# A change to a kernel

A Trainium2 kernel in raw Bass for eight cores. Each change is traced through the code before it is run; then its result is given, and at the end why.

## The inputs

From the reference program:

~~~python
D_MODEL = 1024
BATCH = 8
SEQ = 2048
DEPTH = 1
MEM_LEN = 256
RET_HEADS = 4
RET_DK = 256
RET_DV = 512
RET_CHUNK = 128
ROPE_BASE = 10000.0
DIFF_HEADS = 8
DIFF_D = 64
Q_BLOCK = 128
MEM_HEADS = 4
MEM_D = 256
D_FF = 2816
FFN_RES = 0.5
EPS = 1e-6
NEG = -1e30
N_BRANCH = 3
RET_QK_W = RET_HEADS * RET_DK
RET_V_W = RET_HEADS * RET_DV
DIFF_QK_W = DIFF_HEADS * 2 * DIFF_D
DIFF_V_W = DIFF_HEADS * 2 * DIFF_D
MEM_Q_W = MEM_HEADS * MEM_D
IN_SPLITS = (RET_QK_W, RET_QK_W, RET_V_W, RET_V_W, DIFF_QK_W, DIFF_QK_W, DIFF_V_W, MEM_Q_W, N_BRANCH * D_MODEL)
IN_WIDTH = sum(IN_SPLITS)
kernel_name = "hybrid_retention_diffattn_memory_macaron"
def setup_inputs(seed: int = 0) -> dict:
    key = jax.random.key(seed)
    ks = jax.random.split(key, 32)
    f32 = jnp.float32
    def normal(k, shape, scale):
        return jax.random.normal(k, shape, f32) * scale
    def gain(k, shape):
        return 1.0 + 0.02 * jax.random.normal(k, shape, f32)
    L = DEPTH
    start = jax.random.randint(ks[2], (BATCH, 1), 0, 1024)
    positions = (start + jnp.arange(SEQ)[None, :]).astype(jnp.int32)
    return {
        "x": normal(ks[0], (BATCH, SEQ, D_MODEL), 1.0),
        "mem": normal(ks[1], (BATCH, MEM_LEN, D_MODEL), 1.0),
        "positions": positions,
        "g_ffn1": gain(ks[3], (L, D_MODEL)),
        "w_ffn1_in": normal(ks[4], (L, D_MODEL, 2 * D_FF), D_MODEL ** -0.5),
        "w_ffn1_out": normal(ks[5], (L, D_FF, D_MODEL), D_FF ** -0.5),
        "g_mix": gain(ks[6], (L, D_MODEL)),
        "w_in": normal(ks[7], (L, D_MODEL, IN_WIDTH), D_MODEL ** -0.5),
        "g_diff_q": gain(ks[8], (L, DIFF_D)),
        "g_diff_k": gain(ks[9], (L, DIFF_D)),
        "lam_q1": normal(ks[10], (L, DIFF_D), 0.1),
        "lam_k1": normal(ks[11], (L, DIFF_D), 0.1),
        "lam_q2": normal(ks[12], (L, DIFF_D), 0.1),
        "lam_k2": normal(ks[13], (L, DIFF_D), 0.1),
        "g_diff_out": gain(ks[14], (L, 2 * DIFF_D)),
        "g_mem_q": gain(ks[15], (L, MEM_D)),
        "g_mem_k": gain(ks[16], (L, MEM_D)),
        "g_mem": gain(ks[17], (L, D_MODEL)),
        "w_mem_kv": normal(ks[18], (L, D_MODEL, 2 * MEM_Q_W), D_MODEL ** -0.5),
        "w_br_ret": normal(ks[19], (L, RET_V_W, D_MODEL), RET_V_W ** -0.5),
        "w_br_diff": normal(ks[20], (L, DIFF_V_W, D_MODEL), DIFF_V_W ** -0.5),
        "w_br_mem": normal(ks[21], (L, MEM_Q_W, D_MODEL), MEM_Q_W ** -0.5),
        "w_o": normal(ks[22], (L, D_MODEL, D_MODEL), D_MODEL ** -0.5),
        "g_ffn2": gain(ks[23], (L, D_MODEL)),
        "w_ffn2_in": normal(ks[24], (L, D_MODEL, 2 * D_FF), D_MODEL ** -0.5),
        "w_ffn2_out": normal(ks[25], (L, D_FF, D_MODEL), D_FF ** -0.5),
    }
~~~

## The kernel

This version passes the check below. Parts that the changes do not touch are left out, as marked.

~~~python
import math
from contextlib import ExitStack
import numpy as np
import ml_dtypes
import concourse.bass as bass
import concourse.mybir as mybir
from concourse.bass_utils import run_bass_kernel_spmd
F32 = mybir.dt.float32
BF16 = mybir.dt.bfloat16
I32 = mybir.dt.int32
AF = mybir.ActivationFunctionType
ALU = mybir.AluOpType
S = 2048
D = 1024
KC = 8
DFF = 2816
NT = 4
TT = 512
EPS = 1e-6
NCORES = 8
LAM_INIT = 0.8 - 0.6 * math.exp(0.0)
GAMMA = [1.0 - 2.0 ** (-5.0 - h) for h in range(4)]
# ... lines 23 to 27 left out
OFF_DQ, OFF_DK, OFF_DV, OFF_MQ, OFF_GT = 6144, 7168, 8192, 9216, 10240
# ... lines 29 to 31 left out
CB_ID, CB_O1024, CB_BD64, CB_O256, CB_ONE, CB_TRI, CB_N = 0, 128, 256, 384, 512, 640, 768
# ... lines 33 to 35 left out
    def __init__(self, name, rng=None, bank=False):
# ... lines 37 to 39 left out
        self.rng = rng
        self.bank = bank
        self.under = []
        self.claimed = rng is None
# ... lines 44 to 46 left out
class Op:
    __slots__ = ("eng", "fn", "reads", "writes", "cost", "lat", "sig", "fuse", "tab", "dma")
    def __init__(self, eng, fn, reads, writes, cost, lat=0.0, signal=True, fuse=True, tab=None, dma=None):
        self.eng, self.fn, self.reads, self.writes = eng, fn, reads, writes
        self.cost, self.lat, self.sig, self.fuse, self.tab, self.dma = cost, lat, signal, fuse, tab, dma
class Prog:
    SEM_LAT = 0.06
    def __init__(self, nc, es):
# ... lines 55 to 57 left out
        self.sems = [es.enter_context(nc.semaphore("s_" + n)) for n in ENG_NAMES]
        self.dma_sem_ids = {}
        for q in ("sp", "pool"):
            ids = []
            for i in range(NDMA_SEM):
                ids.append(len(self.sems))
                self.sems.append(es.enter_context(nc.semaphore(f"d_{q}{i}")))
# ... lines 65 to 75 left out
    def buf(self, name, rng=None, bank=False):
# ... lines 77 to 84 left out
    def _need(self, ename, tok):
# ... lines 86 to 91 left out
        assert val <= self.count[sid], f"wait for unsignalled token {tok} (count {self.count[sid]})"
        sn = self.snap.get(tok)
        if sn is not None:
            for i in range(self.nclk):
                if sn[i] > c[i]:
                    c[i] = sn[i]
        if c[sid] < val:
            c[sid] = val
        return True
    def _deps(self, ename, reads, writes):
# ... lines 102 to 107 stand in the diff
                deps.extend(t for t in b.readers if t[0] != me)
        for b in writes:
            if b.last_w is not None:
                deps.append(b.last_w)
            deps.extend(b.readers)
            if not b.claimed:
                for o in b.under:
                    if o.claimed:
                        if o.last_w is not None:
# ... lines 117 to 181 left out
        need = [tok for tok in deps if self._need(eng, tok)]
        fused = None
        if need and op.fuse and eng in ("act", "dve"):
# ... lines 185 to 224 left out
class Sched:
# ... lines 226 to 229 left out
        self.flags = set()
    def spawn(self, gen, prio):
        st = [prio, self.seq, gen, None]
        self.seq += 1
        self.live.append(st)
        self._step(st)
# ... lines 236 to 241 left out
    def run(self):
        P = self.P
# ... lines 244 to 270 left out
    def get(self):
        free = [i for i in self.ids if i not in self.held]
        i = free[0]
        self.held.add(i)
        self.ids.remove(i)
        self.ids.append(i)
        return i
    def put(self, i):
        self.held.discard(i)
# ... lines 280 to 282 left out
        self.plan, self.src, self.where = [], {}, {}
# ... lines 284 to 286 left out
    def add(self, tag, ap, n):
        self.plan.append(tag)
        self.src[tag] = (ap, n)
# ... lines 290 to 299 left out
    def take(self, tag):
        k = self.where[tag]
        return self.tiles[k], self.bufs[k]
    def give(self, tag):
        self.avail.append(self.where.pop(tag))
        self.pump()
def build_program():
    nc = bass.Bass("TRN2", target_bir_lowering=False)
    es = ExitStack()
    with es:
# ... lines 310 to 325 left out
        lamv_d = din("lamv", [1, 384])
# ... lines 327 to 330 left out
        P = Prog(nc, es)
        sch = Sched(P)
        flags = sch.flags
# ... lines 334 to 341 left out
        def fixed(name, n, dt):
            return alloc(es, name, [128, n], dt)[0]
        class Lay:
            def __init__(self, base):
                self.base = base
            def __enter__(self):
                self.st = ExitStack()
                self.st.__enter__()
                cursor[0] = region0[0]
                if self.base > region0[0]:
                    self.pad(self.base - region0[0])
                assert cursor[0] == self.base
                return self
            def __exit__(self, *a):
                self.st.__exit__(None, None, None)
                cursor[0] = self.base
                return False
            def pad(self, n):
                alloc(self.st, f"pad{len(P.ranged)}_{cursor[0]}", [128, n // 4], F32)
            def one(self, name, n, dt, parts=1):
                t, a = alloc(self.st, name, [128, n], dt)
                step = size_of([128, n], dt) // parts
                bs = [P.buf(f"{name}.{i}", (a + i * step, a + (i + 1) * step)) for i in range(parts)]
                return t, (bs[0] if parts == 1 else bs)
            def many(self, name, k, n, dt):
                both = [self.one(f"{name}{i}", n, dt) for i in range(k)]
                return [b[0] for b in both], [b[1] for b in both]
# ... lines 369 to 381 stand in the diff
        wts = [fixed(f"wbuf{i}", 4096, BF16) for i in range(4)]
        b_const = Buf("const")
        b_cbf = Buf("cbf")
        b_eps = Buf("eps")
        b_cret = Buf("cret")
        b_lam = Buf("lam")
        b_gdo = Buf("gdo")
# ... lines 389 to 391 left out
        dssb = [Buf(f"dss{i}") for i in range(4)]
        drcb = [Buf(f"drc{i}") for i in range(4)]
        hTb = [[Buf(f"hT{t}_{k}") for k in range(KC)] for t in range(NT)]
        W = Weights(P, wts, [Buf(f"wbuf{i}") for i in range(4)])
        nsq_s, nrs_s = Slots(range(2)), Slots(range(2))
        def hs(t, k):
            return hT[:, t * 4096 + k * 512:t * 4096 + (k + 1) * 512]
        def hcol(t, k, c):
            return hT[:, t * 4096 + k * 512 + c * 128:t * 4096 + k * 512 + (c + 1) * 128]
        base = cursor[0]
        region0[0] = base
        XB, YB = base, base + 66560
        SB = YB + 32768
        with Lay(XB) as L:
            xT, xTb = L.one("xT", NT * KC * TT, F32, NT * KC)
        with Lay(XB) as L:
            RT, RTb = L.one("RT", NT * 16 * TT, BF16, NT * 4)
        with Lay(XB) as L:
            MO, MOb = L.one("MO", NT * 8 * TT, BF16, NT)
# ... lines 411 to 416 stand in the diff
        with Lay(YB) as L:
            Y, Yb = L.one("Ysum", NT * 8 * TT, BF16, NT * 8)
        with Lay(YB) as L:
            cosT, cosb = L.one("cosT", S, F32, NT)
            sinT, sinb = L.one("sinT", S, F32, NT)
            qr, qrb, kr, krb, kT, kTb, sgt, sgtb = [], [], [], [], [], [], [], []
            for i in range(2):
                for lst, bl, nm, n, dt in ((qr, qrb, "qr", 1024, BF16), (kr, krb, "kr", 1024, BF16),
                                           (kT, kTb, "kT", 1024, BF16), (sgt, sgtb, "sgt", 512, F32)):
                    t_, b_ = L.one(f"{nm}{i}", n, dt)
# ... lines 427 to 437 left out
        with Lay(SB) as L:
            vR, vRb = [], []
            for i in range(2):
                t_, b_ = L.one(f"vR{i}", 4 * TT, BF16, 4)
# ... lines 442 to 444 left out
            for i in range(2):
                t_, b_ = L.one(f"sgR{i}", 4 * TT, BF16, 4)
# ... lines 447 to 453 left out
        with Lay(SB) as L:
# ... lines 455 to 459 left out
            gsb, gsbb = L.many("gsb", 2, TT, F32)
            mqn, mqnb = L.many("mqn", 2, 2 * TT, BF16)
            EM, EMb = L.many("EM", 4, TT, BF16)
        with Lay(SB) as L:
            dq, dqb, dk, dkb = [], [], [], []
            for i in range(2):
                t_, b_ = L.one(f"dq{i}", S, BF16, 4)
                dq.append(t_)
                dqb.append(b_)
                t_, b_ = L.one(f"dk{i}", S, BF16, 4)
                dk.append(t_)
# ... lines 471 to 478 stand in the diff
                dO.append(t_)
                dOb.append(b_)
        pw = [es.enter_context(nc.psum_tensor(f"pw{i}", [128, 1024], F32)) for i in range(4)]
        bkb = [Buf(f"bank{i}", bank=True) for i in range(8)]
        banks_held = set()
        def bk(i):
            return pw[i // 2][:, (i % 2) * 512:(i % 2) * 512 + 512]
        def pool_of(*ids):
            return Slots(ids, banks_held)
        identb = cbf[:, CB_ID:CB_ID + 128]
        ones_d = cbf[:, CB_O1024:CB_O1024 + 128]
        bd64 = cbf[:, CB_BD64:CB_BD64 + 128]
        ones256 = cbf[:, CB_O256:CB_O256 + 128]
        ones1 = cbf[:, CB_ONE:CB_ONE + 128]
        tri = cbf[:, CB_TRI:CB_TRI + 128]
        def mm(out, lhsT, rhs, start, stop, reads, writes, n, sig=None, group=True):
            kw = {} if group else {"skip_group_check": True}
            return Op("pe", lambda e: e.matmul(out, lhsT=lhsT, rhs=rhs, start=start, stop=stop, **kw),
                      reads, writes, max(n, 140) / 2400.0 + 0.003, 0.17, signal=stop if sig is None else sig)
# ... lines 498 to 500 left out
        def act(out, in_, func, reads, writes, n, **kw):
            ptr = sum(not isinstance(kw.get(k, 0.0), (int, float)) for k in ("bias", "scale"))
            c = 0.10 + n / 1200.0 + 0.093 * ptr + (0.19 if "accum_out" in kw else 0.0)
            return Op("act", lambda e: e.activation(out=out, in_=in_, func=func, **kw), reads, writes, c, 0.08,
                      fuse=("accum_out" not in kw), tab=TABS.get(func))
        def stt(out, in0, scalar, in1, op0, op1, reads, writes, n, **kw):
            return Op("dve", lambda e: e.scalar_tensor_tensor(out=out, in0=in0, scalar=scalar, in1=in1, op0=op0, op1=op1,
                                                              **kw), reads, writes, 0.16 + n / 960.0,
                      fuse=("accum_out" not in kw))
        def tt(out, in0, in1, op, reads, writes, n, fast=False, eng="dve"):
            c = 0.16 + n / (1920.0 if fast else 960.0)
            if eng == "pool":
                c = 0.2 + n / 500.0
            return Op(eng, lambda e: e.tensor_tensor(out=out, in0=in0, in1=in1, op=op), reads, writes, c)
        def ts(out, in0, s1, s2, op0, op1, reads, writes, n, fast=False):
            c = 0.16 + n / (1920.0 if fast else 960.0)
            if op1 is None:
                return Op("dve", lambda e: e.tensor_scalar(out=out, in0=in0, scalar1=s1, scalar2=None, op0=op0),
                          reads, writes, c)
            return Op("dve", lambda e: e.tensor_scalar(out=out, in0=in0, scalar1=s1, scalar2=s2, op0=op0, op1=op1),
                      reads, writes, c)
        def cp(out, in_, reads, writes, n, fast=False):
            return Op("dve", lambda e: e.tensor_copy(out=out, in_=in_), reads, writes,
                      0.16 + n / (1920.0 if fast else 960.0))
        def spdma(out, in_, reads, writes, nbytes):
            return Op("sp", lambda e: e.dma_start(out=out, in_=in_), reads, writes, 0.35, dma=nbytes / 190e3)
        def flag(f):
            return lambda: f in flags
        def plan_ffn(tag, wa, wb):
            for b in range(11):
                W.add((tag, "a", b), wa[b], 4096)
                if b % 2 == 1 or b == 10:
                    W.add((tag, "b", b // 2), wb[b // 2][:, 0:(4096 if b < 10 else 2048)], 4096 if b < 10 else 2048)
        def win_blk(c0):
# ... lines 535 to 542 stand in the diff
        for h in range(4):
            W.add(("rqk", h), win_d[h], 4096)
            W.add(("rv", h), win_blk(OFF_RV + h * 512), 4096)
            W.add(("rg", h), win_blk(OFF_RG + h * 512), 4096)
        plan_merge("mr", wbr_d, 4, 0)
        for i in range(4):
            W.add(("mkv", i), wkv_d[i], 4096)
        for i in range(2):
            W.add(("mq", i), win_blk(OFF_MQ + i * 512), 4096)
# ... lines 552 to 559 stand in the diff
        plan_ffn("f2", w2a_d, w2b_d)
        def wv(t, k, n=512):
            return t[:, k * n:(k + 1) * n]
        ms_pool = pool_of(7)
        def norm(xap, xb, t, gcol, done):
# ... lines 565 to 587 left out
        def ffn(tag, xap, xb, after):
# ... lines 589 to 597 left out
            def add(o, t, c, last):
                yield stt(xap(t, c), bk(o), 0.5, xap(t, c), ALU.mult, ALU.add, [bkb[o], xb(t, c)], [xb(t, c)], TT)
                f_out.put(o)
                if last:
                    flags.add((tag, "xc", t, c))
            def outp(pb, t, us, keys):
                wt, wb = W.take((tag, "b", pb))
# ... lines 605 to 633 left out
            for b in range(11):
                wt, wb = W.take((tag, "a", b))
# ... lines 636 to 664 left out
        def x2(t, k):
            src, o = (x2l, t) if t < 2 else (x2h, t - 2)
# ... lines 667 to 670 left out
        def load_consts():
            yield Op("dve", lambda e: e.memset(epsc[:, :], EPS), [], [b_eps], 0.1)
            yield Op("dve", lambda e: e.memset(onec[:, :], 1.0), [], [b_eps], 0.1)
            for t in range(NT):
                parts = 4 if t == 0 else 2
                n = KC // parts
                for i in range(parts):
                    if t == 0 and i == 1:
                        yield spdma(cbf[:, :], cbf_d[:, :], [], [b_cbf], 200000)
                        yield spdma(pvec[:, :], pvec_d[:, :], [], [b_const], 32768)
                    sl = slice(i * n * TT, (i + 1) * n * TT)
                    yield spdma(xT[:, t * 4096 + i * n * TT:t * 4096 + (i + 1) * n * TT], x_d[t][:, sl], [],
                                [x1b(t, k) for k in range(i * n, i * n + n)], n << 18)
                sch.spawn(norm(lambda k, t=t: x1(t, k), lambda k, t=t: x1b(t, k), t, PV_GFFN1, ("f1", "h", t)), 3)
# ... lines 685 to 691 stand in the diff
                yield tt(lamt[:, :], lamv[:, i * 128:i * 128 + 64], lamv[:, i * 128 + 64:i * 128 + 128], ALU.mult,
                         [lamvb], [lamtb], 64)
                yield Op("dve", lambda e, i=i: e.reduce_sum(out=lcol[:, i:i + 1], in_=lamt[:, :],
                                                            axis=mybir.AxisListType.X), [lamtb], [b_lam], 0.2)
# ... lines 696 to 702 stand in the diff
                ang, ta, tb, kf = rp[0], rp[1], rp[2], rp[3]
                ki = kf[:, :].bitcast(I32)
                yield ts(ang[:, :], posi[:, :], pvec[:, PV_INV:PV_INV + 1], None, ALU.mult, None, [posb, b_const],
                         [rpb[0]], TT)
                for which, dst, db in ((0, sinT, sinb), (1, cosT, cosb)):
                    if which == 1:
                        yield ts(ang[:, :], ang[:, :], math.pi / 2.0, None, ALU.add, None, [rpb[0]], [rpb[0]], TT, True)
                    yield ts(ki, ang[:, :], 1.0 / TWO_PI, None, ALU.mult, None, [rpb[0]], [rpb[3]], TT, True)
                    yield stt(ta[:, :], ki, -CW1, ang[:, :], ALU.mult, ALU.add, [rpb[3], rpb[0]], [rpb[1]], TT)
# ... lines 712 to 816 left out
        def r_tail(o, u, h, t, pp, c):
# ... lines 818 to 831 left out
            pb = bk(b).bitcast(BF16)
# ... lines 833 to 840 left out
        def r_core():
            st_pool = pool_of(5, 6)
            for h in range(4):
                for t in range(NT):
# ... lines 845 to 852 left out
                    for c in range(4):
# ... lines 854 to 877 left out
                        if n < 15:
# ... lines 879 to 882 left out
                            for dc in range(2):
                                j = ((n + 1) % 2) * 2 + dc
                                yield act(stbf[j][:, :], bk(st[dc]), AF.Copy, [bkb[st[dc]]], [stbfb[j]], TT,
                                          scale=float(GAMMA[h] ** (128.0 * (n + 1 - 8))))
                        yield flag(("rg", u, c))
                        sch.spawn(r_tail(o, u, h, t, pp, c), 1)
                    if t == 3:
                        for b in st:
                            st_pool.put(b)
# ... lines 892 to 903 stand in the diff
                    yield tt(yap, bk(z), gsb[i][:, :], ALU.mult, [bkb[z], gsbb[i]], [yb], TT)
                    banks.put(z)
                else:
                    yield tt(gsb[i][:, :], bk(z), gsb[i][:, :], ALU.mult, [bkb[z], gsbb[i]], [gsbb[i]], TT)
                    banks.put(z)
                    yield tt(yap, yap, gsb[i][:, :], ALU.add, [yb, gsbb[i]], [yb], TT)
                gsb_s.put(i)
                flags.add((tag, t, c))
            cpb = 8 // nw
            for wi in range(nw):
                wt, wb = W.take((tag, "w", wi))
                gi = wi * 2 // nw
                gt, gb = W.take((tag, "g", gi))
                for t in range(NT):
                    if wi == 0 and wait is not None:
# ... lines 919 to 929 stand in the diff
                            o = k * cpb * 128 + cc * 128
# ... lines 931 to 936 stand in the diff
        mk_pool = pool_of(3, 4, 5, 6, 7)
        mqn_s, EM_s, rlm_s = Slots(range(2)), Slots(range(4)), Slots(range(1))
        def m_load():
            yield spdma(memT[:, :], mem_d[:, :], [], [memTb], 1 << 20)
            flags.add("memT")
        def m_kv():
# ... lines 943 to 945 left out
            for k in range(KC):
# ... lines 947 to 950 left out
                yield mm(bk(m)[:, c256], ones_d, nsq[i][:, c256], k == 0, k == KC - 1, [nsqb[i], b_cbf], [bkb[m]], 256,
                         sig=True)
# ... lines 953 to 963 left out
            for blk in range(2):
                wt, wb = W.take(("mkv", blk))
# ... lines 966 to 997 left out
            for vb in range(2):
                wt, wb = W.take(("mkv", 2 + vb))
# ... lines 1000 to 1064 left out
        def m_proj(banks):
            for t in range(NT):
                for hm in range(4):
                    wt, wb = W.take(("mq", hm // 2))
# ... lines 1069 to 1081 left out
        d_main = pool_of(6, 7)
        qraw_s, dn_s, dO_s = Slots(range(2)), Slots(range(2)), Slots(range(2))
        def d_qk(b, which, h, t):
            pp = h % 2
            yield qraw_s.free
            r = qraw_s.get()
            yield cp(qraw[r][:, :], bk(b), [bkb[b]], [qrawb[r]], TT)
            d_main.put(b)
            yield nsq_s.free
            i = nsq_s.get()
            yield tt(nsq[i][:, :], qraw[r][:, :], qraw[r][:, :], ALU.mult, [qrawb[r]], [nsqb[i]], TT, eng="pool")
            yield d_main.free
            m = d_main.get()
            yield mm(bk(m), bd64, nsq[i][:, :], True, True, [nsqb[i], b_cbf], [bkb[m]], TT)
            nsq_s.put(i)
            yield nrs_s.free
            j = nrs_s.get()
            yield act(nrs[j][:, :], bk(m), AF.Ln, [bkb[m], b_eps], [nrsb[j]], TT, bias=epsc[:, 0:1])
            d_main.put(m)
            yield act(nrs[j][:, :], nrs[j][:, :], AF.Exp, [nrsb[j]], [nrsb[j]], TT, scale=-0.5)
            dst, db, g = (dq[pp], dqb[pp], PV_GDQ) if which == 0 else (dk[pp], dkb[pp], PV_GDK)
            yield stt(dst[:, t * TT:(t + 1) * TT], qraw[r][:, :], pvec[:, g:g + 1], nrs[j][:, :], ALU.mult, ALU.mult,
                      [qrawb[r], nrsb[j], b_const], [db[t]], TT)
            nrs_s.put(j)
            qraw_s.put(r)
            flags.add(("dqk", h, t, which))
        def d_vev(b, g, c):
            v4 = Vd[g][:, :].rearrange("p (c h e) -> p c h e", c=16, h=4)
# ... lines 1110 to 1143 stand in the diff
            yield lambda: all(i not in banks_held for i in range(6))
            for i in range(6):
                banks_held.add(i)
            for n, (h, qt, p) in enumerate(pairs):
                pp, w = h % 2, n % 2
                if p == 0:
                    yield lambda: all(("dqk", h, t, c) in flags for t in range(qt // 2 + 1) for c in range(2))
                diag = p == qt
                for kk in range(2):
                    kt = 2 * p + kk
                    q0 = 128 if (diag and kk == 1) else 0
                    for m in range(2):
                        pr = slice(m * 64, (m + 1) * 64)
                        o = pw[w][:, m * 512 + kk * 256 + q0:m * 512 + kk * 256 + 256]
                        yield mm(o, dk[pp][pr, kt * 128:(kt + 1) * 128], dq[pp][pr, qt * 256 + q0:qt * 256 + 256], kk == 0,
                                 True, [dkb[pp][kt // 4], dqb[pp][qt // 2]], [bkb[2 * w + m]], (256 - q0) // 2,
                                 sig=(kk == 1 or diag), group=False)
                yield lambda: pv_done[0] >= n - 1
                s3 = pw[w][:, :].rearrange("p (m c q) -> p m c q", m=2, c=2)
                e3 = ET[w][:, :].rearrange("p (m c q) -> p m c q", m=2, c=2)
                rd = [bkb[2 * w], bkb[2 * w + 1]]
                if not diag:
                    yield act(ET[w][:, :], pw[w][:, :], AF.Exp, rd, [ETb[w]], 1024, scale=0.125)
                else:
                    yield act(e3[:, :, 0, :], s3[:, :, 0, :], AF.Exp, rd, [ETb[w]], 512, scale=0.125)
                    yield act(e3[:, :, 1, 128:256], s3[:, :, 1, 128:256], AF.Exp, rd, [ETb[w]], 256, scale=0.125)
                    t3 = tri.rearrange("p (o q) -> p o q", o=1).broadcast_to([128, 2, 128])
                    for kk in range(2):
                        blk = e3[:, :, kk, kk * 128:(kk + 1) * 128]
                        yield tt(blk, blk, t3, ALU.mult, [ETb[w], b_cbf], [ETb[w]], 256, True)
                s_done[0] = n + 1
        def d_out():
            tile = None
            for n, (h, qt, p) in enumerate(pairs):
                w = n % 2
                if p == 0:
                    yield lambda: o_free[0] >= h * 8 + qt
                    g, hl = h // 4, h % 4
                    v4 = Vd[g][:, :].rearrange("p (c h e) -> p c h e", c=16, h=4)
                yield lambda: s_done[0] > n
                e3 = ET[w][:, :].rearrange("p (m c q) -> p m c q", m=2, c=2)
                diag = p == qt
                for kk in range(2):
                    kt = 2 * p + kk
                    yield lambda: ("dv", g, kt) in flags
                    for q in range(2):
                        if diag and kk == 1 and q == 0:
                            continue
                        for m in range(2):
                            first = kt == 0 and m == 0
                            last = diag and kk == q
                            yield mm(bk(4 + q)[:, m * 129:(m + 1) * 129], e3[:, m, kk, q * 128:(q + 1) * 128],
                                     v4[:, kt, hl, 0:129], first, last, [ETb[w], Vdb[g]], [bkb[4 + q]], 129,
                                     sig=(m == 1), group=False)
                pv_done[0] = n + 1
                if diag:
                    if qt % 2 == 0:
                        yield dO_s.free
                        tile = dO_s.get()
                    sch.spawn(d_tail(h, qt, tile), 0)
                    if qt == 7:
# ... lines 1205 to 1242 stand in the diff
            pb = bk(b).bitcast(BF16)
# ... lines 1244 to 1251 stand in the diff
            def add(o, t, c):
                yield tt(x2(t, c), bk(o), x2(t, c), ALU.add, [bkb[o], x2b(t, c)], [x2b(t, c)], TT)
                banks.put(o)
                if c == 7:
                    sch.spawn(norm(lambda k: x2(t, k), lambda k: x2b(t, k), t, PV_GFFN2, ("f2", "h", t)), 2)
            for t in range(NT):
                for c in range(8):
                    wt, wb = W.take(("wo", c // 4))
                    yield banks.free
                    o = banks.get()
                    yield lambda: ("md", t, 7) in flags
                    for k in range(KC):
                        q = k * 512 + (c % 4) * 128
                        yield mm(bk(o), wt[:, q:q + 128], Y[:, (t * 8 + k) * TT:(t * 8 + k + 1) * TT], k == 0, k == KC - 1,
                                 [wb, Yb[t * 8 + k]], [bkb[o]], TT)
                    sch.spawn(add(o, t, c), 1)
# ... lines 1268 to 1273 stand in the diff
        outb = Buf("out")
        def after2(t):
            src = x2l if t < 2 else x2h
            for half in range(2):
                sl = slice(half * 2048, half * 2048 + 2048)
                o = (t % 2) * 4096 + half * 2048
                yield lambda: all(("f2", "xc", t, c) in flags for c in range(half * 4, half * 4 + 4))
                yield spdma(out_d[t][:, sl], src[:, o:o + 2048], [x2b(t, k) for k in range(half * 4, half * 4 + 4)],
                            [outb], 1 << 20)
        def main():
# ... lines 1284 to 1293 left out
            yield from merge("mm", lambda t, k: (MO[:, (t * 8 + k) * TT:(t * 8 + k + 1) * TT], MOb[t]), 8, 2, 2, g_banks,
                             lambda t: (lambda: all(("mo", t, hm) in flags for hm in range(4))))
            yield lambda: not banks_held
            sch.spawn(d_score(), 2)
            sch.spawn(d_out(), 1)
            yield from d_proj()
            yield lambda: all(("dif", t, h) in flags for t in range(4) for h in range(8))
            for i in range(6):
# ... lines 1302 to 1309 stand in the diff
            yield from ffn("f2", x2, x2b, after2)
        def m_first():
            yield flag(("rcore", 15))
            yield from m_load()
            yield lambda: ("mkv", 3) in W.where
            yield from m_kv()
            flags.add("mkv")
# ... lines 1317 to 1332 left out
def _consts():
    cret = np.zeros((128, 512), dtype=np.float32)
    idx = np.arange(128, dtype=np.float64)
    for h in range(4):
        g = GAMMA[h]
        keep = (idx[None, :] >= idx[:, None]).astype(np.float64)
        cret[:, h * 128:(h + 1) * 128] = keep * (g ** (-idx - 1.0))[:, None] / 16.0
    cbf = np.zeros((128, CB_N), dtype=np.float32)
    cbf[:, CB_ID:CB_ID + 128] = np.eye(128)
    cbf[:, CB_O1024:CB_O1024 + 128] = 1.0 / 1024.0
    cbf[0:64, CB_BD64:CB_BD64 + 64] = 1.0 / 64.0
    cbf[64:128, CB_BD64 + 64:CB_BD64 + 128] = 1.0 / 64.0
    cbf[:, CB_O256:CB_O256 + 128] = 1.0 / 256.0
    cbf[:, CB_ONE:CB_ONE + 128] = 1.0
    cbf[:, CB_TRI:CB_TRI + 128] = (idx[None, :] >= idx[:, None]).astype(np.float32)
    return cret, cbf.astype(ml_dtypes.bfloat16)
def _pvec(inp):
    pv = np.zeros((128, 64), dtype=np.float32)
    def fm(v):
        return np.ascontiguousarray(np.asarray(v, dtype=np.float32).reshape(-1, 128).T)
    pv[:, PV_GFFN1:PV_GFFN1 + 8] = fm(inp["g_ffn1"][0])
    pv[:, PV_GMIX:PV_GMIX + 8] = fm(inp["g_mix"][0])
    pv[:, PV_GFFN2:PV_GFFN2 + 8] = fm(inp["g_ffn2"][0])
    pv[:, PV_GMEM:PV_GMEM + 8] = fm(inp["g_mem"][0])
    pv[:, PV_GDQ] = np.tile(np.asarray(inp["g_diff_q"][0], dtype=np.float32), 2)
    pv[:, PV_GDK] = np.tile(np.asarray(inp["g_diff_k"][0], dtype=np.float32), 2)
    pv[:, PV_GMQ:PV_GMQ + 2] = fm(inp["g_mem_q"][0])
    pv[:, PV_GMK:PV_GMK + 2] = fm(inp["g_mem_k"][0])
    idx = np.arange(128, dtype=np.float64)
# ... lines 1362 to 1378 left out
def make_in_maps(inp, ncores=NCORES):
    cret, cbf = _consts()
    ffn_cols = [np.concatenate([_span(b * 256, 256), _span(DFF + b * 256, 256)]) for b in range(11)]
    half = [_span(i * 512, 512) for i in range(2)]
# ... lines 1383 to 1424 left out
    return np.stack(outs, axis=0)
~~~

## The check

Each version is built for the chip and then run in the instruction-level simulator with its race detector on. The run must end, and the outputs must be finite and agree with the reference within bounds. A version can fail by a data race, a semaphore race, a deadlock, NaN or inf, wrong values, a read of memory that it has not written, or a refusal by the build. The simulator fills memory that was never written with NaN and refuses most reads of bytes that still belong to an earlier tile.

## Change 1, to the kernel above

~~~diff
--- before.py
+++ after.py
@@ -102,6 +102,7 @@
         deps = []
         me = self.eid[ename]
         for b in reads:
+            assert b.claimed or b.rng is None, b.name
             if b.last_w is not None:
                 deps.append(b.last_w)
             if b.bank:
@@ -369,13 +370,13 @@
         pvec = fixed("pvec_sb", 64, F32)
         cbf = fixed("cbf_sb", CB_N, BF16)
         cret = fixed("cret_sb", 512, F32)
-        gdo = fixed("gdo_sb", 128, F32)
+        gdo = fixed("gdo_sb", 1, F32)
         epsc = fixed("epsc", 1, F32)
         onec = fixed("onec", 1, F32)
         lcol = fixed("lcol", 4, F32)
         ssq = fixed("ssq", 8, F32)
         dss = fixed("dss", 16, F32)
-        drc = fixed("drc", 16, F32)
+        drc = fixed("drc", 32, F32)
         nsq = [fixed(f"nsq{i}", TT, BF16) for i in range(2)]
         nrs = [fixed(f"nrs{i}", TT, F32) for i in range(2)]
         hT = fixed("hT", KC * S, BF16)
@@ -411,6 +412,9 @@
         with Lay(XB) as L:
             DIF, DIFb = L.one("DIF", NT * 8 * TT, BF16, NT * 8)
             Vd, Vdb = L.many("Vd", 2, 16 * 4 * 130, BF16)
+        with Lay(XB) as L:
+            L.pad(32768)
+            Gd, Gdb = L.one("Gd", 8 * TT, F32, 8)
         with Lay(XB) as L:
             x2h, x2hb = L.one("x2h", 2 * KC * TT, F32, 2 * KC)
             x2l, x2lb = L.one("x2l", 2 * KC * TT, F32, 2 * KC)
@@ -471,8 +475,12 @@
                 dkb.append(b_)
             qraw, qrawb = L.many("qraw", 2, TT, F32)
             dn, dnb = L.many("dn", 2, TT, BF16)
-            L.pad(4096)
             ET, ETb = L.many("ET", 2, 1024, BF16)
+            dU, dUb = [], []
+            for i in range(2):
+                t_, b_ = L.one(f"dU{i}", 4 * 258, F32, 2)
+                dU.append(t_)
+                dUb.append(b_)
             dO, dOb = [], []
             for i in range(2):
                 t_, b_ = L.one(f"dO{i}", TT, F32, 4)
@@ -535,8 +543,8 @@
             return win_d[c0 // 512]
         def plan_merge(tag, wsrc, nw, gate):
             for i in range(2):
+                W.add((tag, "g", i), win_blk(OFF_GT + gate * 1024 + i * 512), 4096)
                 W.add((tag, "w", i * nw // 2), wsrc[i * nw // 2], 4096)
-                W.add((tag, "g", i), win_blk(OFF_GT + gate * 1024 + i * 512), 4096)
                 if nw == 4:
                     W.add((tag, "w", i * 2 + 1), wsrc[i * 2 + 1], 4096)
         plan_ffn("f1", w1a_d, w1b_d)
@@ -552,8 +560,8 @@
         plan_merge("mm", wbm_d, 2, 2)
         for g in range(2):
             W.add(("dv", g), win_blk(OFF_DV + g * 512), 4096)
+            W.add(("dk", g), win_blk(OFF_DK + g * 512), 4096)
             W.add(("dq", g), win_blk(OFF_DQ + g * 512), 4096)
-            W.add(("dk", g), win_blk(OFF_DK + g * 512), 4096)
         plan_merge("md", wbd_d, 2, 1)
         for i in range(2):
             W.add(("wo", i), wo_d[i], 4096)
@@ -685,7 +693,7 @@
             flags.add(("f1", "x0"))
             yield spdma(cret[:, :], cret_d[:, :], [], [b_cret], 262144)
             yield spdma(lamv[:, :], lamv_d[0:1, :].broadcast_to([128, 384]), [], [lamvb], 200000)
-            yield spdma(gdo[:, :], lamv_d[0:1, 256:384].broadcast_to([128, 128]), [], [b_gdo], 65536)
+            yield spdma(gdo[:, :], lamv_d[0:1, 256:384].rearrange("a p -> p a"), [], [b_gdo], 512)
             sch.spawn(prep(), 6)
         def prep():
             for i in range(2):
@@ -696,7 +704,7 @@
             yield act(lcol[:, 0:2], lcol[:, 0:2], AF.Exp, [b_lam], [b_lam], 2)
             yield tt(lcol[:, 2:3], lcol[:, 1:2], lcol[:, 0:1], ALU.subtract, [b_lam], [b_lam], 1)
             yield ts(lcol[:, 2:3], lcol[:, 2:3], -LAM_INIT, None, ALU.add, None, [b_lam], [b_lam], 1)
-            yield ts(gdo[:, :], gdo[:, :], 1.0 - LAM_INIT, None, ALU.mult, None, [b_gdo], [b_gdo], 128)
+            yield ts(gdo[:, :], gdo[:, :], 1.0 - LAM_INIT, None, ALU.mult, None, [b_gdo], [b_gdo], 1)
             for t in range(NT):
                 tsl = slice(t * TT, (t + 1) * TT)
                 yield spdma(posi[:, :], pos_d[0:1, tsl].broadcast_to([128, TT]), [], [posb], 262144)
@@ -892,12 +900,20 @@
                     yield lambda: all(("rt", u, c) in flags for c in range(4))
                     flags.add(("rcore", u))
         gsb_s = Slots(range(2))
-        def merge(tag, src, nk, nw, bi, banks, wait):
+        def gate_mm(g, gt, gb, t, c):
+            for k in range(KC):
+                o = k * 512 + (c % 4) * 128
+                yield mm(bk(g), gt[:, o:o + 128], hs(t, k), k == 0, k == KC - 1, [gb, hTb[t][k]], [bkb[g]], TT)
+        def merge(tag, src, nk, nw, bi, banks, wait, pre={}):
             def ev(z, g, t, c):
                 yield gsb_s.free
                 i = gsb_s.get()
-                yield act(gsb[i][:, :], bk(g), AF.Sigmoid, [bkb[g]], [gsbb[i]], TT)
-                banks.put(g)
+                if g is None:
+                    ap, b_ = pre[t, c]
+                    yield act(gsb[i][:, :], ap, AF.Sigmoid, [b_], [gsbb[i]], TT)
+                else:
+                    yield act(gsb[i][:, :], bk(g), AF.Sigmoid, [bkb[g]], [gsbb[i]], TT)
+                    banks.put(g)
                 yb = Yb[t * 8 + c]
                 yap = Y[:, (t * 8 + c) * TT:(t * 8 + c + 1) * TT]
                 if bi == 0:
@@ -919,11 +935,11 @@
                         yield wait(t)
                     for cc in range(cpb):
                         c = wi * cpb + cc
-                        yield banks.free
-                        g = banks.get()
-                        for k in range(KC):
-                            o = k * 512 + (c % 4) * 128
-                            yield mm(bk(g), gt[:, o:o + 128], hs(t, k), k == 0, k == KC - 1, [gb, hTb[t][k]], [bkb[g]], TT)
+                        g = None
+                        if (t, c) not in pre:
+                            yield banks.free
+                            g = banks.get()
+                            yield from gate_mm(g, gt, gb, t, c)
                         yield banks.free
                         z = banks.get()
                         for k in range(nk):
@@ -931,6 +947,7 @@
                             ap, b_ = src(t, k)
                             yield mm(bk(z), wt[:, o:o + 128], ap, k == 0, k == nk - 1, [wb, b_], [bkb[z]], TT)
                         sch.spawn(ev(z, g, t, c), 1)
+                flags.add((tag, "half", wi))
                 W.give((tag, "w", wi))
                 if wi * 2 % nw == nw - 2 or nw == 2:
                     W.give((tag, "g", gi))
@@ -1110,34 +1127,54 @@
             yield cp(v4[:, c, :, 0:128], bk(b).rearrange("p (h e) -> p h e", h=4), [bkb[b]], [Vdb[g]], TT)
             d_main.put(b)
             flags.add(("dv", g, c))
+        def d_v(g, first):
+            v4 = Vd[g][:, :].rearrange("p (c h e) -> p c h e", c=16, h=4)
+            yield Op("dve", lambda e, v4=v4: e.memset(v4[:, :, :, 128:130], 1.0), [], [Vdb[g]], 0.3)
+            for c in range(16):
+                if not first:
+                    yield lambda: s_done[0] >= 36 + c * 6
+                wt, wb = W.take(("dv", g))
+                yield d_main.free
+                b = d_main.get()
+                for k in range(KC):
+                    yield mm(bk(b), hcol(c // 4, k, c % 4), wv(wt, k), k == 0, k == KC - 1, [wb, hTb[c // 4][k]],
+                             [bkb[b]], TT)
+                sch.spawn(d_vev(b, g, c), 2)
+            W.give(("dv", g))
         def d_proj():
-            for g in range(2):
-                v4 = Vd[g][:, :].rearrange("p (c h e) -> p c h e", c=16, h=4)
-                yield Op("dve", lambda e, v4=v4: e.memset(v4[:, :, :, 128:130], 1.0), [], [Vdb[g]], 0.3)
-                wt, wb = W.take(("dv", g))
-                for c in range(16):
+            yield from d_v(0, True)
+            sch.spawn(d_v(1, False), 9)
+            for h in range(8):
+                g, hl = h // 4, h % 4
+                if h >= 2:
+                    yield flag(("datt", h - 2))
+                for i in range(8):
+                    t, which = i // 2, 1 - i % 2
+                    if h >= 1:
+                        yield lambda: s_done[0] >= (h - 1) * 36 + i * 4 - 4
+                    yield lambda: (("dq" if which == 0 else "dk"), g) in W.where
+                    wt, wb = W.take(("dq" if which == 0 else "dk", g))
                     yield d_main.free
                     b = d_main.get()
                     for k in range(KC):
-                        yield mm(bk(b), hcol(c // 4, k, c % 4), wv(wt, k), k == 0, k == KC - 1, [wb, hTb[c // 4][k]],
-                                 [bkb[b]], TT)
-                    sch.spawn(d_vev(b, g, c), 2)
-                W.give(("dv", g))
-                for hl in range(4):
-                    h = g * 4 + hl
-                    if h >= 2:
-                        yield flag(("datt", h - 2))
-                    for t in range(NT):
-                        for which in (1, 0):
-                            wt, wb = W.take(("dq" if which == 0 else "dk", g))
-                            yield d_main.free
-                            b = d_main.get()
-                            for k in range(KC):
-                                o = k * 512 + hl * 128
-                                yield mm(bk(b), wt[:, o:o + 128], hs(t, k), k == 0, k == KC - 1, [wb, hTb[t][k]], [bkb[b]], TT)
-                            sch.spawn(d_qk(b, which, h, t), 2)
-                W.give(("dq", g))
-                W.give(("dk", g))
+                        o = k * 512 + hl * 128
+                        yield mm(bk(b), wt[:, o:o + 128], hs(t, k), k == 0, k == KC - 1, [wb, hTb[t][k]], [bkb[b]], TT)
+                    sch.spawn(d_qk(b, which, h, t), 2)
+                if hl == 3:
+                    W.give(("dk", g))
+                    W.give(("dq", g))
+            yield lambda: s_done[0] >= 252
+            for i in range(8):
+                t, c = i // 2, i % 2
+                yield lambda: s_done[0] >= 254 + i * 4
+                gt, gb = W.take(("md", "g", 0))
+                yield d_main.free
+                b = d_main.get()
+                yield from gate_mm(b, gt, gb, t, c)
+                sch.spawn(d_gev(b, i), 2)
+        def d_gev(b, i):
+            yield cp(Gd[:, i * TT:(i + 1) * TT], bk(b), [bkb[b]], [Gdb[i]], TT)
+            d_main.put(b)
         pairs = [(h, qt, p) for h in range(8) for qt in range(8) for p in range(qt + 1)]
         s_done, pv_done, o_free = [0], [0], [0]
         def d_score():
@@ -1205,38 +1242,38 @@
                         flags.add(("datt", h))
         def d_tail(h, qt, tile):
             half = qt % 2
-            for q in range(2):
-                i = half * 2 + q
-                B = bk(4 + q)
-                r2 = drc[:, i * 4:i * 4 + 2]
-                rn = drc[:, i * 4 + 2:i * 4 + 3]
-                dcol = dO[tile][:, i * 128:(i + 1) * 128]
-                yield Op("dve", lambda e, r2=r2, B=B: e.reciprocal(out=r2, in_=B[:, 128:258:129]), [bkb[4 + q]], [drcb[i]], 0.2)
-                yield tt(rn, drc[:, i * 4 + 1:i * 4 + 2], lcol[:, 2:3], ALU.mult, [drcb[i], b_lam], [drcb[i]], 1)
-                yield ts(dcol, B[:, 0:128], drc[:, i * 4:i * 4 + 1], None, ALU.mult, None, [bkb[4 + q], drcb[i]],
-                         [dOb[tile][i]], 128)
-                yield stt(dcol, B[:, 129:257], rn, dcol, ALU.mult, ALU.add, [bkb[4 + q], drcb[i], dOb[tile][i]],
-                          [dOb[tile][i]], 128)
+            t = qt // 2
+            u = (h * 4 + t) % 4
+            raw = dU[u % 2]
+            rawb = dUb[u % 2]
+            r4 = raw[:, :].rearrange("p (i e) -> p i e", i=4)
+            p4 = pw[2][:, :].rearrange("p (i e) -> p i e", i=2)
+            yield cp(r4[:, half * 2:half * 2 + 2, :], p4[:, :, 0:258], [bkb[4], bkb[5]], [rawb[half]], 516)
             o_free[0] = h * 8 + qt + 1
-            sq = 4 * ((h * 4 + qt // 2) % 4)
-            sb_ = dssb[(h * 4 + qt // 2) % 4]
+            if half == 0:
+                return
+            cc, el = drc[:, u * 8:u * 8 + 4], drc[:, u * 8 + 4:u * 8 + 8]
+            l0, l1 = raw[:, 128:1032:258], raw[:, 257:1032:258]
+            s4 = dss[:, 4 * u:4 * u + 4]
+            sb_ = dssb[u]
+            yield Op("dve", lambda e: e.reciprocal(out=cc, in_=l1), rawb, [drcb[u]], 0.18)
+            yield stt(cc, l0, lcol[:, 2:3], cc, ALU.mult, ALU.mult, rawb + [drcb[u], b_lam], [drcb[u]], 4)
+            yield stt(el, l0, EPS, l0, ALU.mult, ALU.mult, rawb + [drcb[u]], [drcb[u]], 4)
             yield dn_s.free
             j = dn_s.get()
-            for q in range(2):
-                i = half * 2 + q
+            for i in range(4):
                 dcol = dO[tile][:, i * 128:(i + 1) * 128]
+                yield stt(dcol, r4[:, i, 129:257], cc[:, i:i + 1], r4[:, i, 0:128], ALU.mult, ALU.add,
+                          [rawb[i // 2], drcb[u]], [dOb[tile][i]], 170)
                 yield stt(dn[j][:, i * 128:(i + 1) * 128], dcol, 1.0, dcol, ALU.mult, ALU.mult, [dOb[tile][i]],
-                          [dnb[j], sb_], 160, accum_out=dss[:, sq + i:sq + i + 1])
-            if half == 0:
-                dn_s.put(j)
-                return
-            s4 = dss[:, sq:sq + 4]
-            yield act(s4, s4, AF.Ln, [sb_, b_eps], [sb_], 4, scale=1.0 / 128.0, bias=epsc[:, 0:1])
+                          [dnb[j], sb_], 200, accum_out=s4[:, i:i + 1])
+            yield stt(s4, s4, 1.0 / 128.0, el, ALU.mult, ALU.add, [sb_, drcb[u]], [sb_], 4)
+            yield act(s4, s4, AF.Ln, [sb_], [sb_], 4)
             yield act(s4, s4, AF.Exp, [sb_], [sb_], 4, scale=-0.5)
             for i in range(4):
                 dcol = dO[tile][:, i * 128:(i + 1) * 128]
-                yield stt(dn[j][:, i * 128:(i + 1) * 128], dcol, dss[:, sq + i:sq + i + 1], gdo[:, :], ALU.mult, ALU.mult,
-                          [dOb[tile][i], sb_, b_gdo], [dnb[j]], 128)
+                yield ts(dn[j][:, i * 128:(i + 1) * 128], dcol, s4[:, i:i + 1], None, ALU.mult, None,
+                         [dOb[tile][i], sb_], [dnb[j]], 128, True)
             dO_s.put(tile)
             yield d_main.free
             b = d_main.get()
@@ -1244,8 +1281,8 @@
             for i in range(4):
                 yield tp(pb[:, i * 128:(i + 1) * 128], dn[j][:, i * 128:(i + 1) * 128], [dnb[j]], [bkb[b]], i == 3)
             dn_s.put(j)
-            t = qt // 2
-            yield cp(DIF[:, (t * 8 + h) * TT:(t * 8 + h + 1) * TT], pb[:, 0:512], [bkb[b]], [DIFb[t * 8 + h]], TT)
+            yield ts(DIF[:, (t * 8 + h) * TT:(t * 8 + h + 1) * TT], pb[:, 0:512], gdo[:, 0:1], None, ALU.mult, None,
+                     [bkb[b], b_gdo], [DIFb[t * 8 + h]], TT)
             d_main.put(b)
             flags.add(("dif", t, h))
         def wo(banks):
@@ -1268,6 +1305,9 @@
             for i in range(2):
                 W.give(("wo", i))
         def x_back(t0):
+            if t0 == 0:
+                yield flag(("md", "half", 0))
+                yield lambda: all(("md", t, c) in flags for t in range(NT) for c in range(2))
             for t in (t0, t0 + 1):
                 yield spdma((x2l if t < 2 else x2h)[:, (t % 2) * 4096:(t % 2 + 1) * 4096], xs_d[t], [xsb[t]],
                             [x2b(t, k) for k in range(KC)], 1 << 21)
@@ -1302,8 +1342,9 @@
                 banks_held.discard(i)
             sch.spawn(x_back(0), 3)
             d_banks = pool_of(0, 1, 2, 3)
+            pre = {(i // 2, i % 2): (Gd[:, i * TT:(i + 1) * TT], Gdb[i]) for i in range(8)}
             yield from merge("md", lambda t, k: (DIF[:, (t * 8 + k) * TT:(t * 8 + k + 1) * TT], DIFb[t * 8 + k]), 8, 2, 1,
-                             d_banks, None)
+                             d_banks, None, pre)
             sch.spawn(x_back(2), 3)
             yield from wo(pool_of(4, 5, 6))
             yield lambda: all(i not in banks_held for i in range(7))
~~~

### Trace

1. Hunks in order.
 - `_deps`: new assert that every read buffer is claimed or has no range.
 - Fixed tensors: `gdo` 128 to 1 column, `drc` 16 to 32.
 - New `Gd` at XB+32768, 8 parts of 2048 bytes.
 - Layout at SB: `pad(4096)` gone, `dU` two tiles of 4*258 fp32 added.
 - Weight plan: "g" before "w", "dk" before "dq".
 - `gdo` DMA becomes a [128,1] column, and its scaling covers 1 column.
 - `merge`: `gate_mm`, `pre`, and a "half" flag.
 - `d_proj` is split: `d_v(1)` is a separate task, projections are paced by `s_done`, and eight gates go to `Gd`.
 - `d_tail`: raw copy of banks 4 and 5, unnormalised combine, gain after the transpose.
 - `x_back(0)` waits on the md flags.
 - `main` builds `pre`.

2. `Gd` placement. DIF is 4*8*512*2 = 32768 bytes, at XB..XB+32768. Each Vd is 16*4*130*2 = 16640 bytes, so Vd[0] spans 32768..49408 and Vd[1] ends at 66048. Gd spans 32768..49152, inside Vd[0]. Who still reads Vd[0]? Heads 0 to 3, pairs 0 to 143. Gates start at `s_done[0] >= 252`, and `pv_done[0] >= n - 1` keeps the PV products within about two pairs, so those readers are issued and recorded. The claim code sees them through `under`.

3. Does `x_back(0)` overwrite Gd? x2l starts at XB+32768, and its t=0 part is exactly Gd. Gd reads are the sigmoids in `ev` for c in 0, 1. The task waits for `("md","half",0)` and for all `("md", t, c)` with c<2, which are set after each `ev`. Both half flags are set in the merge, so the loads are issued after the readers and the wait can be met.

4. Weights, four tiles. At `d_proj` start: dv0, dk0, dq0, dv1. `W.give(("dv",0))` brings dk1. After head 3, giving dk0 and dq0 brings dq1 and md g0. Giving dv1 brings md w0, and after head 7 g1 and w1 arrive. `W.take(("md","g",0))` therefore finds its tag. The four-part merge order g0,w0,w1,g1,w2,w3 has g0 and w0 as its first two items and w1 third as before. No missing key appears.

5. Can the pacing lock? Head 1, i=7 waits for `s_done` 24, and head 0 alone gives 36. Head 2, i=7 waits for 36+24 = 60, and head 1 brings 72. Head 7, i=7 waits for 240, below head 6's end at 252. `d_v(1)`, c=15, waits for 126, which head 3 reaches using Vd[0]. Head 4 needs `("dv",1,kt)` only after 144. The last gate waits for 282 of 288. Banks 6 and 7: `d_qk` puts its first bank before it gets the next. No cycle.

6. `d_tail` shapes. `p4` is [128,2,512], cut to [128,2,258]; `r4` half is [128,2,258]. Columns 0..257 are written by the m=0 and m=1 products of 129. `l0` picks 128, 386, 644, 902 and `l1` picks 257, 515, 773, 1031: four each. One PSUM tensor input on VectorE is legal.

7. Mathematics. cc = l0*(-lambda)/l1, so dcol = U0 + cc*U1 is l0 times the old value. The variance gets `EPS`*l0^2, which equals the old normalisation scaled. The gain acts on the feature, which after the transpose is the partition, so `gdo[:, 0:1]` fits. The DMA source gives one fp32 per partition. Values hold.

8. `dU` reuse: u equals t, slot t%2. Could tile t's raw copy be issued before tile t-2's tail reads? `dO_s` has two slots, and a third tile needs a `dO_s.put`, which follows the raw reads. Tails have equal priority and t-2 starts a whole tile earlier, so it frees first. Only a strange overtaking would break this; the deciding scheduler lines are left out.

9. The new assert. Gd parts are claimed by `d_gev` and nothing overlapping is written before the merge. Both `rawb` parts are written before the half-1 reads. Y is first written by the bi=0 merge. No printed read precedes its write; reclaiming lines are left out.

10. SBUF space, since everything is live around the SB layout. Fixed tensors per partition: 256 (pvec) + 1536 (cbf) + 2048 (cret) + 4+4+4 (gdo, epsc, onec) + 16 + 32 + 64 + 128 = 4092. Adding nsq 2048, nrs 4096, hT 32768 and wbuf 32768 gives 75772. XB to YB is 66560 and YB to SB is 32768, so SB = 175100 with no alignment rounding.

11. Layout at SB: dq and dk 4*4096 = 16384; qraw 4096; dn 2048; ET 4096; dU 2*4*258*4 = 8256; dO 4096. The sum is 38976, and the end is 175100 + 38976 = 214076. Before the change, the fixed part was 444 larger (gdo 512 and drc 64 against 4 and 128) and the layout 34816, so it ended at 210360.

12. The limit. The Trainium skill's SBUF page gives 224 KiB active per partition less 16 KiB of DMA descriptor scratch, about 208 KiB, or 212992 bytes. The old end leaves 2632 bytes. The new end is 1084 over, and rounding small tensors up only adds. Could the layout overlay something else? `Lay.__enter__` allocates a real pad up to `base`, so these bytes come from the allocator on top of the fixed tensors. The removed pad's 4096 does not pay for dU's 8256. Whether `Bass("TRN2", target_bir_lowering=False)` reserves exactly 16 KiB is not printed.

13. Weighing. The synchronisation, arithmetic and weight order close. The `dU` overtaking is remote. The space total crosses the documented usable size by about 1 KiB on every schedule and would be met at allocation, before any simulation. The forecast is a refusal by the build, with doubt only about the exact reserve. If it fits, the riskiest new access is Gd over Vd[0], closed by `yield lambda: s_done[0] >= 252`.

Verdict before the run: the build refuses it (chance of passing: 36 in 100).

### Result

The version was refused by the build.

~~~text
AssertionError: ran out of SBUF while allocating tensor dO1 (dt.float32[128, 512]); need 2048B, have 704B (base=228640, top=229344)
  line 1458, in kernel: _NC_CACHE["nc"] = build_program()
  line 486, in build_program: t_, b_ = L.one(f"dO{i}", TT, F32, 4)
  line 363, in one: t, a = alloc(self.st, name, [128, n], dt)
  line 339, in alloc: t = st.enter_context(nc.sbuf_tensor(name, list(shape), dt))
~~~

## Trying a fix

Steps 11 and 12 found it: `dU` adds 8256 bytes, the removed pad frees 4096. At `dO1` the allocator needs 2048B and has 704B, so 1344 bytes lack. Combining in place inside `dU` makes `dO` unnecessary and returns 4096; indexing by `tile` guards reuse.

~~~diff
--- before.py
+++ after.py
@@ -482,9 +482,4 @@
                 dU.append(t_)
                 dUb.append(b_)
-            dO, dOb = [], []
-            for i in range(2):
-                t_, b_ = L.one(f"dO{i}", TT, F32, 4)
-                dO.append(t_)
-                dOb.append(b_)
         pw = [es.enter_context(nc.psum_tensor(f"pw{i}", [128, 1024], F32)) for i in range(4)]
         bkb = [Buf(f"bank{i}", bank=True) for i in range(8)]
@@ -1245,6 +1240,6 @@
             t = qt // 2
             u = (h * 4 + t) % 4
-            raw = dU[u % 2]
-            rawb = dUb[u % 2]
+            raw = dU[tile]
+            rawb = dUb[tile]
             r4 = raw[:, :].rearrange("p (i e) -> p i e", i=4)
             p4 = pw[2][:, :].rearrange("p (i e) -> p i e", i=2)
@@ -1263,8 +1258,8 @@
             j = dn_s.get()
             for i in range(4):
-                dcol = dO[tile][:, i * 128:(i + 1) * 128]
-                yield stt(dcol, r4[:, i, 129:257], cc[:, i:i + 1], r4[:, i, 0:128], ALU.mult, ALU.add,
-                          [rawb[i // 2], drcb[u]], [dOb[tile][i]], 170)
-                yield stt(dn[j][:, i * 128:(i + 1) * 128], dcol, 1.0, dcol, ALU.mult, ALU.mult, [dOb[tile][i]],
+                dcol = r4[:, i, 0:128]
+                yield stt(dcol, r4[:, i, 129:257], cc[:, i:i + 1], dcol, ALU.mult, ALU.add,
+                          [rawb[i // 2], drcb[u]], [rawb[i // 2]], 170)
+                yield stt(dn[j][:, i * 128:(i + 1) * 128], dcol, 1.0, dcol, ALU.mult, ALU.mult, [rawb[i // 2]],
                           [dnb[j], sb_], 200, accum_out=s4[:, i:i + 1])
             yield stt(s4, s4, 1.0 / 128.0, el, ALU.mult, ALU.add, [sb_, drcb[u]], [sb_], 4)
@@ -1272,7 +1267,7 @@
             yield act(s4, s4, AF.Exp, [sb_], [sb_], 4, scale=-0.5)
             for i in range(4):
-                dcol = dO[tile][:, i * 128:(i + 1) * 128]
+                dcol = r4[:, i, 0:128]
                 yield ts(dn[j][:, i * 128:(i + 1) * 128], dcol, s4[:, i:i + 1], None, ALU.mult, None,
-                         [dOb[tile][i], sb_], [dnb[j]], 128, True)
+                         [rawb[i // 2], sb_], [dnb[j]], 128, True)
             dO_s.put(tile)
             yield d_main.free
~~~

The layout should end at 228640 - 2048 = 226592, which is 2752 bytes below 229344. Each combine writes columns 0 to 127 of its own block, leaving `l0` and `l1` intact, and `dO_s.put(tile)` still follows the last read. In-place fp32 accumulation was already used in the old tail. The remaining risk is a second fault in the rest of the change, such as the one-column `gdo` DMA or the weight order, which the refusal hid. Chance of passing: 77 in 100.

The patched version passed the check.

The run confirms that the layout fits without `dO` and that the in-place combine agrees with the reference; it was not run on a chip. The patch cures the fault. It gives up the separate result tiles and their four-part tracking: two `dcol` blocks now share `rawb[i // 2]`. The step from `dU[u % 2]` to `dU[tile]` was not tested alone, so its need is not proven. No other place needs mending.

## Why change 1 failed

The rule that decides is the allocator's top, which the message states; it lies 32 bytes below the 224 KiB per partition of the Trainium skill's SBUF page. `Lay.__enter__` pads from the fixed tensors up to `base`, so the last tensors of the SB layout meet that limit. The earlier kernel had the pad and `dO` but no `dU`; with small tensors rounded to 32 bytes, likely, it left about 2400 bytes.

On a chip. The build refuses this version, so no program exists and nothing reaches a chip.

The trace in hindsight. The forecast of a refusal was right, and steps 10 to 12 decided it; 75772, 175100 and 38976 recount correctly as unrounded sums. Step 12 is false in two sizes. "The new end is 1084 over": the message gives 2048 - 704 = 1344. "The old end leaves 2632 bytes": about 2400, if small tensors are rounded to 32 bytes (likely). The difference of 260 is a top 32 bytes lower and 228 more bytes below the layout, of which that rounding explains 100. The result settles step 12's doubt: about 16 KiB is reserved. Steps 8 and 9 rested in part on left-out scheduler and claim lines. The patched version ran with the new assert, which did not fire. The overtaking doubted in step 8 was not shown to be a fault, and the patched version indexes `dU[tile]` instead.

To carry over. When a change replaces a pad with new tiles in a layout that ends near the top of SBUF, add up fixed tensors, region bases and the layout in bytes, with rounding of small tensors and the 16 KiB scratch, and compare the end with the limit.
